# A change to a kernel

A Trainium2 kernel in Tile for eight cores. Each change is traced through the code before it is run; then its result is given, and at the end why.

## The inputs

From the reference program:

~~~python
D_MODEL = 1024
BATCH = 1
SEQ = 256
DEPTH = 2
ATTN_HEAD_DIM = 64
ATTN_HEADS = D_MODEL // 256
ATTN_V_DIM = 2 * ATTN_HEAD_DIM
ATTN_QK_WIDTH = ATTN_HEADS * 2 * ATTN_HEAD_DIM
ATTN_V_WIDTH = ATTN_HEADS * ATTN_V_DIM
Q_BLOCK = 128
ROPE_THETA = 10000.0
SSM_GROUP_CH = 16
SSM_GROUPS = D_MODEL // 32
SSM_WIDTH = SSM_GROUPS * SSM_GROUP_CH
SSM_STATE = 64
SSM_DT_MIN = 1e-3
SSM_DT_MAX = 1e-1
N_BRANCHES = 2
OFF_K = ATTN_QK_WIDTH
OFF_V = OFF_K + ATTN_QK_WIDTH
OFF_U = OFF_V + ATTN_V_WIDTH
OFF_G = OFF_U + SSM_WIDTH
IN_WIDTH = OFF_G + N_BRANCHES * D_MODEL
D_FF = 256 * ((8 * D_MODEL // 3 + 255) // 256)
N_EXPERTS = 8
TOP_K = 2
MOE_BLOCK = 256
RMS_EPS = 1e-6
kernel_name = "hybrid_diffattn_s5_moe_encoder"
~~~

The reference program's inputs, by name, type and shape, before any split over the cores:

~~~text
x: bfloat16 [1, 256, 1024]
norm_mix: bfloat16 [2, 1024]
w_in: bfloat16 [2, 1024, 4096]
attn_lambda: bfloat16 [2, 4, 64]
attn_subln: bfloat16 [2, 128]
ssm_lam_re: bfloat16 [2, 2, 32, 64]
ssm_lam_im: bfloat16 [2, 2, 32, 64]
ssm_log_dt: bfloat16 [2, 2, 32]
ssm_b_re: bfloat16 [2, 2, 32, 64, 16]
ssm_b_im: bfloat16 [2, 2, 32, 64, 16]
ssm_c_re: bfloat16 [2, 2, 32, 16, 64]
ssm_c_im: bfloat16 [2, 2, 32, 16, 64]
ssm_d: bfloat16 [2, 512]
w_glu: bfloat16 [2, 512, 512]
w_branch: bfloat16 [2, 2, 512, 1024]
w_out: bfloat16 [2, 1024, 1024]
norm_ffn: bfloat16 [2, 1024]
ffn_w1: bfloat16 [1, 1024, 2816]
ffn_w3: bfloat16 [1, 1024, 2816]
ffn_w2: bfloat16 [1, 2816, 1024]
moe_router: bfloat16 [1, 1024, 8]
moe_w1: bfloat16 [1, 8, 1024, 2816]
moe_w3: bfloat16 [1, 8, 1024, 2816]
moe_w2: bfloat16 [1, 8, 2816, 1024]
norm_final: bfloat16 [1024]
~~~

## The kernel

This version passes the check below. Parts that the changes do not touch are left out, as marked.

~~~python
import math
from collections import deque
from contextlib import ExitStack
import numpy as np
import ml_dtypes
import concourse.bass as bass
import concourse.tile as tile
from concourse import mybir
BF = mybir.dt.bfloat16
F32 = mybir.dt.float32
ALU = mybir.AluOpType
ACTF = mybir.ActivationFunctionType
AX = mybir.AxisListType
NK = 73
TWO_PI = 6.283185
MAGIC = 12582912.0
EPS = 1e-6
def input_shard_spec():
    ab = ("core_a", "core_b", "hbm")
    return {
        "x": (None, ab, None),
        "ssm_lam_re": (None, None, ab, None),
# ... lines 23 to 43 left out
    mult = np.zeros((4, NK), np.float32)
# ... lines 45 to 51 left out
    mult = np.broadcast_to(mult.reshape(-1), (128, 4 * NK))
# ... lines 53 to 61 left out
    rope = np.concatenate([cos, cos, -sin, sin], axis=1).astype(np.float32)
    rope = np.concatenate([rope, rope * 0.125], axis=0)
# ... lines 64 to 67 left out
def kernel(tc, ins, outs):
    nc = tc.nc
    V, A, G, S, P = nc.vector, nc.scalar, nc.gpsimd, nc.sync, nc.tensor
# ... lines 71 to 74 left out
    RG = [list(range(8))]
    W0, W1, W2, W3 = 2, 3, 6, 8
    with ExitStack() as st:
# ... lines 78 to 86 left out
        def mmps(shape, dt=F32, name="mm"):
            return ps.tile(shape, dt, name=name, tag="mm")
        xb = wk.tile([128, 256], BF, name="xb")
        S.dma_start(out=xb[:], in_=ins["x"].rearrange("o j (fq f) -> (o j fq) f", fq=4))
        cf = cst.tile([128, cf_np.shape[1]], F32, name="cf")
        cb = cst.tile([128, 384], BF, name="cb")
        A.preload_act_table(ACTF.Exp)
        onesf = wk.tile([128, 128], F32, name="onesf")
        V.memset(onesf[:], 1.0)
        neghalf = cst.tile([128, 1], F32, name="neghalf")
        V.memset(neghalf[:], -0.5)
        wd = cst.tile([128, 512], BF, name="wd")
# ... lines 99 to 101 left out
        G.affine_select(out=b3, in_=o3, pattern=[[-4, 32], [0, 4]], compare_op=ALU.is_ge, fill=0.0, base=0, channel_multiplier=1)
        G.affine_select(out=b3, in_=b3, pattern=[[4, 32], [0, 4]], compare_op=ALU.is_ge, fill=0.0, base=3, channel_multiplier=-1)
        G.affine_select(out=cb[:, 0:128], in_=onesf[:], pattern=[[-1, 128]], compare_op=ALU.is_equal, fill=0.0, base=0, channel_multiplier=1)
        econ = cst.tile([128, 1], F32, name="econ")
        G.memset(econ[:], math.e)
        def gain(src, name, eng=S):
            t = cst.tile([128, 256], BF, name=name)
            ap = src.rearrange("(fq f) -> fq f", fq=4)
            apb = bass.AP(ap.tensor, ap.offset, [[0, 32], [256, 4], [1, 256]])
            return t, (lambda: eng.dma_start(out=t[:], in_=apb))
# ... lines 112 to 114 left out
        dm = pd.tile([128, 512], F32, name="dm")
        def warm(n_):
            for i_ in range(n_):
                P.matmul(dm[:], wd[:, 0:128], wd[:], start=True, stop=True)
        def smps(shape, dt=F32, name="sm"):
            return pq.tile(shape, dt, name=name, tag="sm")
        raw = []
        def load_raw(l, go, go2):
            pr = wk.tile([8, 128], BF, name=f"pr{l}")
            ld = wk.tile([4, 2], BF, name=f"ld{l}")
            dd = wk.tile([2, 32], BF, name=f"dd{l}")
            bt = wk.tile([128, 2, 4, 16], BF, name=f"bt{l}")
            ct = wk.tile([64, 2, 128], BF, name=f"ct{l}")
            raw.append((pr, ld, dd, bt, ct))
            go(S.dma_start, out=pr[0:4, :], in_=ins["ssm_lam_re"][l].rearrange("d (pair g) p -> (d pair) (g p)", g=2))
            go(S.dma_start, out=pr[4:8, :], in_=ins["ssm_lam_im"][l].rearrange("d (pair g) p -> (d pair) (g p)", g=2))
            go(S.dma_start, out=ld[:], in_=ins["ssm_log_dt"][l].rearrange("d (pair g) -> (d pair) g", g=2))
            for ri, ncn in enumerate(("ssm_c_re", "ssm_c_im")):
                cs = ins[ncn][l].rearrange("d (pair g) h p -> g (d pair) h p", g=2)
                for g in range(2):
                    go2(S.dma_start, out=ct[:, ri, 64 * g:64 * g + 64], in_=cs[g])
            for ri, nb in enumerate(("ssm_b_re", "ssm_b_im")):
                go2(S.dma_start, out=bt[:, ri], in_=ins[nb][l].rearrange("d (pair g) p h -> (g p) (d pair) h", g=2))
            go2(S.dma_start, out=dd[:], in_=ins["ssm_d"][l].rearrange("(pair c) -> pair c", pair=2))
            go2(S.dma_start, out=lamt[l][:], in_=ins["attn_lambda"][l].partition_broadcast(128))
            if l == 0:
                go2(S.dma_start, out=subln[:], in_=ins["attn_subln"].rearrange("l e -> e l"), allow_slow_non_contiguous=True)
        lamt = [cst.tile([128, 4, 64], BF, name=f"lamt{l}") for l in range(2)]
        subln = cst.tile([128, 2], BF, name="subln")
        raw_late = []
        load_raw(0, lambda f, **k: f(**k), lambda f, **k: raw_late.append((f, k)))
        xn_r = [exb.tile([128, 8, 256], BF, name=f"xn_r{i}") for i in range(2)]
        rs_r = [exb.tile([128, 8, 256], BF, name=f"rs_r{i}") for i in range(2)]
        a_r = [exb.tile([128, 8, 128], BF, name="a_r")] * 2
        s_r = [exb.tile([128, 4, 256], BF, name="s_r")] * 2
        h_r = xn_r[1][:].rearrange("p a f -> p (a f)")
        g_r = exb.tile([128, 2], F32, name="g_r")
# ... lines 152 to 156 left out
        sems = list(cc.sems)
        def exchange(dst, src, dst_tile, **pat):
            sem = sems.pop(0)
            inc = cc.remote_dma_broadcast_einops(dst, src, remote_sem=sem, **pat)
            return lambda: cc.wait_inc(sem, inc, acquire=[dst_tile[:]])
        pid = S.partition_id()
        head = pid // 2
        half = pid % 2
        SYNC = mybir.DependencyInfo(mybir.DependencyClass.Sync, mybir.DependencyReason.DATA)
        pending = deque()
        def release(n, marker):
            for _ in range(n):
                if pending:
                    d = pending.popleft()()
                    tc.add_manual_dep(d.ins, marker.ins.name, SYNC, reason="load window")
        def defer(fn, *a, **k):
            pending.append(lambda: fn(*a, **k))
        NC1, NC2 = 256, 256 + 4 * NK + 128
        xcur = wk.tile([128, 256], F32, name="x0", tag="xcur", bufs=2)
        blk = cf[:, 0:128]
        mult = cf[:, NC1:NC1 + 4 * NK].rearrange("p (c k) -> p c k", c=4)
# ... lines 178 to 180 left out
        rk = cst.tile([128, 2, 128], F32, name="ropek")
        rq = cst.tile([128, 128], F32, name="ropeq")
        def load_win(l, go):
            w = ovl.tile([128, 8, 704], BF, name=f"win{l}", offset=0)
            src = ins["w_in"][l].rearrange("(k p) c -> p k c", p=128)
            go[0](S.dma_start, out=w[:, :, 0:64], in_=src[:, :, bass.ds(1536 + pid * 64, 64)])
            for k in range(2):
                go[1 + k](S.dma_start, out=w[:, 4 * k:4 * k + 4, 64:192], in_=src[:, 4 * k:4 * k + 4, bass.ds(512 + head * 128, 128)])
            if l == 0:
                go[3](S.dma_start, out=rk[:], in_=rope_d[0:256, :].rearrange("(t p) c -> p t c", p=128))
            go[3](S.dma_start, out=w[:, :, 320:448], in_=src[:, :, bass.ds(head * 128, 128)])
            if l == 0:
                go[3](S.dma_start, out=rq[:], in_=rope_d[bass.ds(half * 128 + 256, 128), :])
            go[3](S.dma_start, out=w[:, :, 192:320], in_=src[:, :, bass.ds(1024 + head * 128, 128)])
            go[4](S.dma_start, out=w[:, :, 448:576], in_=src[:, :, bass.ds(2048 + pid * 128, 128)])
            go[5](S.dma_start, out=w[:, :, 576:704], in_=src[:, :, bass.ds(3072 + pid * 128, 128)])
            return w
        def now(f, **k):
            f(**k)
        def u_now(f, **k):
            f(**k)
        def k_now(f, **k):
            f(**k)
            for f_, k_ in raw_late[:8]:
                f_(**k_)
            for f_, k_ in raw_late[8:]:
                raw_defer.append((f_, k_))
        raw_defer = []
        win = [load_win(0, [u_now, k_now, defer, defer, defer, defer]), None]
        def load_mix(l, go):
            def T(shape, name, o):
                return ovl.tile(shape, BF, name=f"{name}{l}", offset=11264 + o)
# ... lines 213 to 216 left out
            wgp = ovl.tile([128, 4, 4, 128], BF, name=f"wgp{l}", offset=36864)
# ... lines 218 to 225 left out
            def perm():
                for k in range(4):
                    G.tensor_copy(out=wgp[:, :, k].rearrange("p a (R x) -> p a R x", x=16),
                                  in_=wg[:].rearrange("p a (R k x) -> p a k R x", k=4, x=16)[:, :, k])
            return wgp, wb0, wb1, wo, perm
        for f_, k_ in raw_defer:
            defer(f_, **k_)
        mixw = [load_mix(0, defer), None]
        wr = cst.tile([128, 8, 8], F32, name="wr")
        wrb = wk.tile([128, 8, 8], BF, name="wrb")
        f1 = ovl.tile([128, 8, 352], BF, name="f1", offset=19456)
        f3 = ovl.tile([128, 8, 352], BF, name="f3", offset=19456 + 5632)
        f2 = ovl.tile([128, 3, 1024], BF, name="f2", offset=19456 + 11264)
        load_raw(1, defer, defer)
        for i, (nm, l) in enumerate((("norm_ffn", 0), ("norm_mix", 1))):
            t_, ld_ = gain(ins[nm][l], f"g{nm}{l}")
            (g_ffn if i == 0 else g_mix)[l] = t_
            pending.append(ld_)
        defer(S.dma_start, out=f1[:], in_=ins["ffn_w1"][0].rearrange("(k p) f -> p k f", p=128))
        defer(S.dma_start, out=f3[:], in_=ins["ffn_w3"][0].rearrange("(k p) f -> p k f", p=128))
        defer(S.dma_start, out=f2[:, 0:2], in_=ins["ffn_w2"][0, 0:256].rearrange("(k p) d -> p k d", p=128))
        defer(S.dma_start, out=f2[0:96, 2], in_=ins["ffn_w2"][0, 256:352])
        defer(S.dma_start, out=cf[:, NC2:], in_=cf_d[:, NC2:])
        defer(S.dma_start, out=cb[:, 128:384], in_=cb_d[:, 128:384])
        defer(S.dma_start, out=wrb[:], in_=ins["moe_router"][0].rearrange("(k p) e -> p k e", p=128))
        g_ffn[1], ld_ = gain(ins["norm_ffn"][1], "gffn1")
        pending.append(ld_)
        g_fin, ld_ = gain(ins["norm_final"], "gfin")
        pending.append(ld_)
        WINDOWS = dict(mixA0=32, mixB0=4, rs0=2, ag1=8, rs1=5, mixA1=12, mixB1=3, rs2=3)
        def insert(at, fn):
            tail = [pending.popleft() for _ in range(at)]
            rest = list(pending)
            pending.clear()
            pending.extend(tail)
            r = fn()
            pending.extend(rest)
            return r
        m1 = big.tile([128, 11, 8, 256], BF, name="m1", offset=0)
        m3a = big.tile([128, 5, 8, 256], BF, name="m3a", offset=45056)
        m3b = None
        mview = [ins[nm][0, 0].rearrange("(k p) (j c) -> j p k c", p=128, c=256) for nm in ("moe_w1", "moe_w3")]
        def load_m(i, j):
            t = m1[:, j] if i == 0 else (m3a[:, j] if j < 5 else m3b[:, j - 5])
            return S.dma_start(out=t, in_=mview[i][j])
        for j in range(11):
            defer(load_m, 0, j)
            defer(load_m, 1, j)
        def rstd_of(ssum_ps, n, name):
            ms = wk.tile([128, 1], F32, name="ms" + name, tag="ms", bufs=2)
            V.tensor_scalar(out=ms[:], in0=ssum_ps, scalar1=1.0 / n, scalar2=EPS, op0=ALU.mult, op1=ALU.add)
            r = wk.tile([128, 1], F32, name="rs" + name, tag="rstd", bufs=2)
            G.tensor_tensor(out=r[:], in0=ms[:], in1=neghalf[:], op=ALU.pow)
            return r
        def norm_rstd(x, name, hook=lambda i: None, w0=W0, w1=W1):
            sq = wk.tile([128, 256], F32, name="sq" + name, tag="sq", bufs=1)
            ss = wk.tile([128, 1], F32, name="ss" + name, tag="ss", bufs=2)
            A.activation(out=sq[:], in_=x[:], func=ACTF.Square, accum_out=ss[:])
            hook(0)
            warm(w0)
            pt = smps([128, 1], name="pt" + name)
            P.matmul(pt[:], blk, ss[:], start=True, stop=True)
            r = rstd_of(pt[:], 1024.0, name)
            hook(1)
            warm(w1)
            return r
        def norm_ag(x, g, dst, name, hook=lambda i: None, w0=W0, w1=W1, w2=W2):
            r = norm_rstd(x, name, hook, w0, w1)
            xn = wk.tile([128, 256], BF, name="xn" + name, tag="xn", bufs=2)
            V.scalar_tensor_tensor(out=xn[:], in0=x[:], scalar=r[:], in1=g[:], op0=ALU.mult, op1=ALU.mult)
            pt = smps([128, 2, 32, 4], BF, name="tp" + name)
            for dd in range(2):
                P.transpose(pt[:, dd].rearrange("p j q -> p (j q)"), xn[:, dd * 128:(dd + 1) * 128], identb)
            hook(2)
            pay = wk.tile([128, 4, 2, 32], BF, name="pay" + name, tag="pay", bufs=2)
            mk_ = V.tensor_copy(out=pay[:], in_=pt[:].rearrange("p d j q -> p q d j"))
# ... lines 302 to 304 left out
        def rs_send(psums, scale, dst, name, scale_ap=None):
            part = wk.tile([128, 2, 4, 256], BF, name="part" + name, tag="part")
            for t in range(2):
                for n in range(2):
                    o = part[:, t, 2 * n:2 * n + 2].rearrange("p a b -> p (a b)")
                    sc = scale if scale_ap is None else scale_ap[:, t:t + 1]
                    if n == 0:
                        A.activation(out=o, in_=psums[t][n], func=ACTF.Copy, scale=sc)
                    else:
                        mk_ = V.tensor_scalar(out=o, in0=psums[t][n], scalar1=sc, scalar2=None, op0=ALU.mult)
            exchange(dst[:], part[:].rearrange("p t q f -> p (t q) f"), dst,
                     rearrange="R (S q) tf f -> S (q tf) R f", sizes=dict(q=16))()
            return mk_
        def rs_pre(x, name):
            acc = smps([128, 256], name="acc" + name)
            P.matmul(acc[:], identf, x[:], start=True, stop=False)
            return acc
        def rs_recv(acc, src, name):
            for r in range(8):
                P.matmul(acc[:], identb, src[:, r], start=False, stop=(r == 7))
            xn = wk.tile([128, 256], F32, name="x" + name, tag="xcur", bufs=2)
            V.tensor_copy(out=xn[:], in_=acc[:])
            return xn, acc
        mxst = ExitStack()
        wx = mxst.enter_context(tc.sbuf_pool(name="wx", bufs=1))
        smz = wx.tile([128, 2, 4, 4, 32], BF, name="smz")
        V.memset(smz[:], 0.0)
        caz = ovl.tile([128, 2, 4, 8, 32], BF, name="caz", offset=40960)
        V.memset(caz[:], 0.0)
        eyb = cst.tile([128, 128], BF, name="eyb")
        def bc(ap, shape):
            return ap.broadcast_to(shape)
        lams = [None, None]
        def pexp(o, i, shape):
            G.tensor_tensor(out=o, in0=econ[:].broadcast_to(shape) if len(shape) == 2 else econ[:].unsqueeze(2).broadcast_to(shape), in1=i, op=ALU.pow)
        def lam_prep(l):
            t = wx.tile([128, 2, 64], F32, name=f"lamp{l}", tag="lamp")
            V.tensor_tensor(out=t[:], in0=lamt[l][:, 0:4:2], in1=lamt[l][:, 1:4:2], op=ALU.mult)
            r = wx.tile([128, 2], F32, name=f"lamr{l}", tag="lamr")
            V.reduce_sum(out=r[:], in_=t[:], axis=AX.X)
            e = wx.tile([128, 2], F32, name=f"lame{l}", tag="lame")
            if l == 0:
                A.activation(out=e[:], in_=r[:], func=ACTF.Exp)
            else:
                pexp(e[:], r[:], [128, 2])
            lams[l] = e
        def lam_fin(l):
            e = lams[l]
            nl = cst.tile([128, 1], F32, name=f"nlam{l}")
            V.tensor_tensor(out=nl[:], in0=e[:, 1:2], in1=e[:, 0:1], op=ALU.subtract)
            V.tensor_scalar(out=nl[:], in0=nl[:], scalar1=-(0.8 - 0.6 * math.exp(-0.3 * l)), scalar2=None, op0=ALU.add)
            lams[l] = nl
        def s5_prep(l, out, wp):
            pr, ld, dd, bt, ct = raw[l]
            n = f"s5_{l}_"
            ldx = wp.tile([4, 2, 64], BF, name=n + "ldx")
            V.tensor_copy(out=ldx[:], in_=bc(ld[:].unsqueeze(2), [4, 2, 64]))
            tp = smps([128, 16], BF, name=n + "tp")
            P.transpose(tp[:, 0:8], pr[:], identb[0:8, 0:8])
            P.transpose(tp[:, 8:12], ldx[:].rearrange("p g q -> p (g q)"), identb[0:4, 0:4])
            par = wp.tile([128, 12], F32, name=n + "par")
            V.tensor_copy(out=par[:], in_=tp[:, 0:12])
            lre, lim, ldt = par[:, 0:4], par[:, 4:8], par[:, 8:12]
            dt = wp.tile([128, 4], F32, name=n + "dt")
            A.activation(out=dt[:], in_=ldt, func=ACTF.Exp)
            yield
            nn = wp.tile([128, 4], F32, name=n + "nn")
            n2 = wp.tile([128, 4], F32, name=n + "n2")
            V.tensor_tensor(out=nn[:], in0=lre, in1=lre, op=ALU.mult)
            V.tensor_tensor(out=n2[:], in0=lim, in1=lim, op=ALU.mult)
            V.tensor_tensor(out=nn[:], in0=nn[:], in1=n2[:], op=ALU.add)
            V.reciprocal(out=nn[:], in_=nn[:])
            yield
            rt = wp.tile([128, 2, 4], F32, name=n + "rt")
            V.tensor_tensor(out=rt[:, 0], in0=lre, in1=dt[:], op=ALU.mult)
            V.scalar_tensor_tensor(out=rt[:, 1], in0=lim, scalar=1.0 / (2 * math.pi), in1=dt[:], op0=ALU.mult, op1=ALU.mult)
            mg = wp.tile([128, 4, 9], F32, name=n + "mg")
            V.tensor_tensor(out=mg[:], in0=bc(rt[:, 0].unsqueeze(2), [128, 4, 9]), in1=mult[:, :, 0:9], op=ALU.mult)
            mge = wp.tile([128, 4, 9], F32, name=n + "mge")
            A.activation(out=mge[:], in_=mg[:], func=ACTF.Exp)
            if l == 0:
                A.preload_act_table(ACTF.Sin)
            ua = wp.tile([128, 2, 4, NK], F32, name=n + "ua")
            ua_at = wp.last
            V.tensor_tensor(out=ua[:, 1], in0=bc(rt[:, 1].unsqueeze(2), [128, 4, NK]), in1=mult, op=ALU.mult)
            rr = wp.tile([128, 2, 4, NK], F32, name=n + "rr")
            yield
# ... lines 392 to 395 left out
            trigs = wp.tile([128, 2, 4, 9], F32, name=n + "trig")
            A.activation(out=trigs[:], in_=rr[:, :, :, 0:9], func=ACTF.Sin, scale=TWO_PI)
            V.tensor_tensor(out=rr[:, :, :, 9:73], in0=ua[:, :, :, 9:73], in1=rr[:, :, :, 9:73], op=ALU.subtract)
            cps = smps([128, 2, 64], BF, name=n + "cps")
            for ri in range(2):
                P.transpose(cps[:, ri], ct[:, ri], identb[0:64, 0:64])
            cT = wp.tile([128, 2, 4, 16], F32, name=n + "cT")
            cv = cps[:].rearrange("p r (c h) -> p r c h", h=16)
            A.activation(out=cT[:], in_=cv, func=ACTF.Copy)
            trigb = wx.tile([128, 2, 4, 64], BF, name=n + "trigb", tag="trigb")
            A.activation(out=trigb[:], in_=rr[:, :, :, 9:73], func=ACTF.Sin, scale=TWO_PI)
            A.preload_act_table(ACTF.Silu if l else ACTF.Exp)
            lrn = wp.tile([128, 2, 4], F32, name=n + "lrn")
            V.tensor_tensor(out=lrn[:, 0], in0=lre, in1=nn[:], op=ALU.mult)
            V.tensor_tensor(out=lrn[:, 1], in0=lim, in1=nn[:], op=ALU.mult)
            yield
            pw = wp.tile([128, 2, 4, 9], F32, name=n + "pw")
            for ri in range(2):
                V.tensor_tensor(out=pw[:, ri], in0=mge[:], in1=trigs[:, ri], op=ALU.mult)
            m2 = wp.tile([128, 4, 4, 8, 16], F32, name=n + "m2")
            def prod(eng, o, a, pwv, k0, nk):
                eng.tensor_tensor(out=o, in0=bc(a.unsqueeze(2), [128, 4, nk, 16]),
                                  in1=bc(pwv[:, :, k0:k0 + nk].unsqueeze(3), [128, 4, nk, 16]), op=ALU.mult)
            prod(G, m2[:, 0], cT[:, 0], pw[:, 0], 0, 8)
            V.tensor_scalar(out=pw[:, 0, :, 8], in0=pw[:, 0, :, 8], scalar1=-1.0, scalar2=None, op0=ALU.add)
            am = pw[:, :, :, 8]
            ww = wp.tile([128, 2, 4], F32, name=n + "ww")
            t1 = wp.tile([128, 4, 4], F32, name=n + "t1")
# ... lines 424 to 428 left out
            wq = wp.tile([128, 2, 4, 4], F32, name=n + "wq")
            q = wp.tile([128, 4, 4, 4], F32, name=n + "q")
            wwb = bc(ww[:].unsqueeze(3), [128, 2, 4, 4])
            V.tensor_tensor(out=q[:, 0:2], in0=wwb, in1=pw[:, :, :, 0:4], op=ALU.mult)
            V.tensor_tensor(out=q[:, 2:4], in0=wwb, in1=pw[:, ::-1, :, 0:4], op=ALU.mult)
# ... lines 434 to 436 left out
            m = wp.tile([128, 4, 4, 4, 16], F32, name=n + "m", at=ua_at)
            sm = smz
            def comb(eng, ri, i, op):
                for g in range(2):
                    hp = slice(64 * g, 64 * g + 64)
                    eng.tensor_tensor(out=sm[hp, ri, :, :, 16 * g:16 * g + 16], in0=m[hp, i], in1=m[hp, i + 1], op=op)
            prod(G, m[:, 2], bt[:, 0], wq[:, 1], 0, 4)
            prod(G, m[:, 3], bt[:, 1], wq[:, 0], 0, 4)
            prod(V, m[:, 0], bt[:, 0], wq[:, 0], 0, 4)
            prod(V, m[:, 1], bt[:, 1], wq[:, 1], 0, 4)
            comb(V, 0, 0, ALU.subtract)
            comb(V, 1, 2, ALU.add)
            prod(G, m2[:, 1], cT[:, 1], pw[:, 1], 0, 8)
            prod(G, m2[:, 2], cT[:, 0], pw[:, 1], 0, 8)
            prod(G, m2[:, 3], cT[:, 1], pw[:, 0], 0, 8)
            lam_prep(l)
            rho = wp.tile([128, 2, 4], F32, name=n + "rho")
            V.tensor_tensor(out=rho[:, 0], in0=mge[:, :, 8], in1=mge[:, :, 8], op=ALU.mult)
            V.tensor_tensor(out=rho[:, 1], in0=rho[:, 0], in1=rho[:, 0], op=ALU.mult)
            yield
            sw = wx.tile([128, 2, 4, 128], BF, name=n + "sw", tag="sw")
            for ri in range(2):
                tps = mmps([128, 4, 128], BF, name=n + f"tps{ri}")
                for c in range(4):
                    P.transpose(tps[:, c], sm[:, ri, c].rearrange("p b h -> p (b h)"), identb)
                if ri == 0:
                    A.activation(out=sw[:, ri], in_=tps[:], func=ACTF.Copy)
                else:
                    V.tensor_copy(out=sw[:, ri], in_=tps[:])
            dx = wp.tile([2, 4, 32], BF, name=n + "dx")
            V.tensor_copy(out=dx[:], in_=bc(dd[:].unsqueeze(1), [2, 4, 32]))
            tpd = smps([128, 2], BF, name=n + "tpd")
            P.transpose(tpd[:], dx[:].rearrange("p g q -> p (g q)"), identb[0:2, 0:2])
            dcol = wp.tile([128, 2], F32, name=n + "dcol")
            V.tensor_copy(out=dcol[:], in_=tpd[:])
            dg = wp.tile([128, 2, 128], BF, name=n + "dg")
            for pair in range(2):
                G.tensor_scalar(out=dg[:, pair], in0=identf, scalar1=dcol[:, pair:pair + 1], scalar2=None, op0=ALU.mult)
            d0 = wx.tile([128, 4, 64], F32, name=n + "d0", tag="d0")
            A.activation(out=d0[:], in_=bc(rho[:, 1].unsqueeze(2), [128, 4, 64]), func=ACTF.Copy)
            G.memset(d0[:, :, 0:1], 0.0)
            out.update(sw=sw, trigb=trigb, d0=d0)
            yield
            ca = caz
            cac = wp.tile([128, 2, 4, 8, 16], BF, name=n + "cac", at=ua_at)
            V.tensor_tensor(out=cac[:, 0], in0=m2[:, 0], in1=m2[:, 1], op=ALU.subtract)
            yield
            V.scalar_tensor_tensor(out=cac[:, 1].rearrange("p a b c -> p (a b c)"), in0=m2[:, 2].rearrange("p a b c -> p (a b c)"), scalar=-1.0,
                                   in1=m2[:, 3].rearrange("p a b c -> p (a b c)"), op0=ALU.mult, op1=ALU.subtract)
            for ri in range(2):
                for g in range(2):
                    hp = slice(64 * g, 64 * g + 64)
                    if ri == 0:
                        G.tensor_copy(out=ca[hp, ri, :, :, 16 * g:16 * g + 16], in_=cac[hp, ri])
                    else:
                        A.activation(out=ca[hp, ri, :, :, 16 * g:16 * g + 16], in_=cac[hp, ri], func=ACTF.Copy)
            yield
            fg = mmps([128, 2, 4, 32], name=n + "fg")
            for pair in range(2):
# ... lines 496 to 505 left out
            tt = wx.tile([128, 2, 4, 32], BF, name=n + "tt", tag="tt")
            A.activation(out=tt[:], in_=fg[:], func=ACTF.Copy)
            out.update(ca=ca, tt=tt)
        class Scratch:
            def __init__(self, base, size):
                self.off, self.end = base, base + size
            def tile(self, shape, dt, name, at=None):
                nb = int(np.prod(shape[1:])) * (2 if dt == BF else 4)
                nb = (nb + 31) // 32 * 32
                if at is None:
                    at = self.off
                    self.off += nb
                    assert self.off <= self.end, (self.off, self.end)
                t = big.tile(shape, dt, name=name, offset=at)
                self.last = at
                return t
        def start_prep(l):
            s5w[l] = {}
            return s5_prep(l, s5w[l], Scratch(45056 + 5 * 4096, 6 * 4096))
        def pump(g, k):
            if g is None:
                return
            for _ in range(k):
                if next(g, 0) == 0:
                    return
# ... lines 531 to 533 left out
        def hook0(i):
            if i == 0:
                A.dma_start(out=cf[:, NC1:NC2], in_=cf_d[:, NC1:NC2])
                G.affine_select(out=identf, in_=onesf[:], pattern=[[-1, 128]], compare_op=ALU.is_equal, fill=0.0, base=0, channel_multiplier=1)
            else:
                pump(gen0, 1)
        mk_ag0 = norm_ag(xb, g_mix[0], xn_r[0], "mix0", hook0, 0, 0, 8)
        G.tensor_copy(out=eyb[:].rearrange("p (i c) -> p i c", i=4), in_=ey)
        pump(gen0, 5)
        V.tensor_copy(out=xcur[:], in_=xb[:])
        def mixer(l, x, mk0, gen=None):
            with tc.sbuf_pool(name=f"mx{l}", bufs=1) as wm:
                return mixer_(l, x, wm, mk0, gen)
        def mixer_(l, x, wm, mk0, gen):
            n = f"L{l}_"
            X = xn_r[2 * l]
            w = win[l]
            wg, wb0, wb1, wo = mixw[l][:4]
            sp = s5w[l]
            release(WINDOWS[f"mixA{l}"], mk0)
            def mov(k):
                return X[:, :, k * 32:(k + 1) * 32]
            xk = wk.tile([128, 8, 256], BF, name=n + "xk", tag="part")
# ... lines 557 to 566 left out
            u = wm.tile([128, 2, 64], BF, name=n + "u", tag="u")
            A.activation(out=u[:], in_=ups[:], func=ACTF.Copy)
            pump(gen, 1)
            if l == 0:
                warm(2)
            kp = mmps([128, 2, 128], name=n + "kp")
            for t in range(2):
                for k in range(8):
                    P.matmul(kp[:, t], xk[:, k, t * 128:(t + 1) * 128], w[:, k, 64:192], start=(k == 0), stop=(k == 7))
            vv = wm.tile([128, 2, 128], BF, name=n + "vv", tag="vv")
            kq = wm.tile([128, 3, 128], BF, name=n + "kq", tag="kq")
            t1 = wm.tile([128, 3, 2, 64], BF, name=n + "rt1", tag="rt1")
            t2 = wm.tile([128, 3, 2, 64], BF, name=n + "rt2", tag="rt2")
            def rope(src, cs, o, nt):
                s4 = src.rearrange("p t (c e) -> p t c e", c=2)
                V.tensor_tensor(out=t1[:, o:o + nt], in0=s4, in1=bc(cs[:, :, 0:64].unsqueeze(2), [128, nt, 2, 64]), op=ALU.mult)
                for h in range(2):
                    V.tensor_tensor(out=t2[:, o:o + nt, :, 32 * h:32 * h + 32], in0=s4[:, :, :, 32 - 32 * h:64 - 32 * h],
                                    in1=bc(cs[:, :, 64 + 32 * h:96 + 32 * h].unsqueeze(2), [128, nt, 2, 32]), op=ALU.mult)
                V.tensor_tensor(out=kq[:, o:o + nt], in0=t1[:, o:o + nt].rearrange("p t c e -> p t (c e)"),
                                in1=t2[:, o:o + nt].rearrange("p t c e -> p t (c e)"), op=ALU.add)
            qp = mmps([128, 128], name=n + "qp")
            for k in range(8):
                P.matmul(qp[:], xk[:, k, bass.ds(phalf * 128, 128)], w[:, k, 320:448], start=(k == 0), stop=(k == 7))
            rope(kp[:], rk[:], 0, 2)
            pump(gen, 1)
            sps = mmps([128, 2, 2, 2, 64], name=n + "sps")
            for ri in range(2):
                for d in range(2):
                    for pair in range(2):
                        uu = u[:, pair] if d == 0 else u[:, pair, ::-1]
                        P.matmul(sps[:, ri, d, pair], sp["sw"][:, ri, d * 2 + pair], uu, start=True, stop=True)
            rope(qp[:].unsqueeze(1), rq[:].unsqueeze(1), 2, 1)
            tp = smps([128, 3, 128], BF, name=n + "kqT")
            for i in range(3):
                P.transpose(tp[:, i], kq[:, i], identb)
            kqT = wm.tile([128, 3, 128], BF, name=n + "kqTs", tag="kqT")
            A.activation(out=kqT[:], in_=tp[:], func=ACTF.Copy)
            vp = mmps([128, 2, 128], name=n + "vp")
            for t in range(2):
                for k in range(8):
                    P.matmul(vp[:, t], xk[:, k, t * 128:(t + 1) * 128], w[:, k, 192:320], start=(k == 0), stop=(k == 7))
            A.activation(out=vv[:], in_=vp[:], func=ACTF.Copy)
            trigb = sp["trigb"]
            sv = sps[:].rearrange("p r d pair i -> p r (d pair) i")
            zc = wm.tile([128, 2, 4, 64], F32, name=n + "zc", tag="zc")
            zs = wm.tile([128, 2, 4, 64], F32, name=n + "zs", tag="zs")
            zi = wm.tile([128, 2, 4, 64], F32, name=n + "zi", tag="zi")
# ... lines 615 to 620 left out
            xs = wm.tile([128, 2, 4, 66], BF, name=n + "xs", tag="xs")
            G.memset(xs[:, :, :, 0:1], 0.0)
            pump(gen, 1)
            pt = wm.tile([128, 2, 256], BF, name=n + "p", tag="p")
            mx = wm.tile([128, 2], F32, name=n + "mx", tag="mx")
            den = wm.tile([128, 2], F32, name=n + "den", tag="den")
# ... lines 627 to 633 left out
            def gates(g):
                for k in range(8):
                    P.matmul(gp[:, g], w[:, k, 448 + 128 * g:576 + 128 * g], mov(k), start=(k == 0), stop=(k == 7))
            gates(0)
            for c in range(2):
                V.tensor_reduce(out=mx[:, c:c + 1], in_=scs[c][:], axis=AX.X, op=ALU.max, negate=True)
                A.activation(out=pt[:, c], in_=scs[c][:], func=ACTF.Exp, bias=mx[:, c:c + 1], accum_out=den[:, c:c + 1])
            pump(gen, 1)
            wT = wm.tile([128, 2, 2, 128], BF, name=n + "wT", tag="wT")
            for c in range(2):
                wtp = smps([128, 2, 128], BF, name=n + f"wtp{c}")
                for i in range(2):
                    P.transpose(wtp[:, i], pt[:, c, i * 128:(i + 1) * 128], identb)
                A.activation(out=wT[:, c], in_=wtp[:], func=ACTF.Copy)
            op = smps([128, 2, 128], name=n + "op")
            for c in range(2):
                for t in range(2):
                    P.matmul(op[:, c], wT[:, c, t], vv[:, t], start=(t == 0), stop=(t == 1))
            gates(1)
            if l == 0:
                win[1] = insert(3, lambda: load_win(1, [defer] * 6))
            pump(gen, 99)
            A.preload_act_table(ACTF.Gelu)
            lam_fin(l)
            nlam = lams[l]
            lam_init = 0.8 - 0.6 * math.exp(-0.3 * l)
            sg = cst.tile([128, 1], F32, name=f"sg{l}")
            G.tensor_scalar(out=sg[:], in0=subln[:, l:l + 1], scalar1=1.0 - lam_init, scalar2=None, op0=ALU.mult)
            mixw[l][4]()
            z = wm.tile([128, 2, 4, 64], BF, name=n + "z", tag="z")
            for ri in range(2):
                V.tensor_tensor_scan(out=z[:, ri].rearrange("p c i -> p (c i)"), data0=sp["d0"][:].rearrange("p c i -> p (c i)"),
                                     data1=zi[:, ri].rearrange("p c i -> p (c i)"), initial=0.0, op0=ALU.mult, op1=ALU.add)
            th = wm.tile([128, 2, 256], BF, name=n + "th", tag="th")
            yc = wm.tile([128, 2, 4, 64], BF, name=n + "yc", tag="yc")
            ys = wm.tile([128, 2, 4, 64], BF, name=n + "ys", tag="ys")
# ... lines 670 to 674 left out
            V.tensor_tensor(out=xs[:, 1, :, 1:65], in0=yc[:, 1], in1=ys[:, 0], op=ALU.add)
            pump(gen, 99)
            yp = mmps([64, 4, 64], name=n + "yp")
            for ps_ in range(2):
                for pair in range(2):
                    for i in range(4):
                        o = yp[32 * pair:32 * pair + 32, i]
                        tpz = (0, 32 * pair)
                        if ps_ == 0:
                            P.matmul(o, sp["tt"][:, pair, i], u[:, pair], start=(i == 0), stop=False, tile_position=tpz)
                        P.matmul(o, sp["ca"][:, ps_, pair, 4 + i], xs[:, ps_, pair, 0:64], start=False, stop=False, tile_position=tpz)
                        P.matmul(o, sp["ca"][:, ps_, 2 + pair, 4 + i], xs[:, ps_, 2 + pair, 0:64][:, ::-1], start=False, stop=(ps_ == 1 and i == 3), tile_position=tpz)
            V.reciprocal(out=den[:], in_=den[:])
            cl = wm.tile([128, 1], F32, name=n + "cl", tag="cl")
            V.tensor_tensor(out=cl[:], in0=den[:, 1:2], in1=nlam[:], op=ALU.mult)
            o1 = wm.tile([128, 128], F32, name=n + "o1", tag="o1")
            V.tensor_scalar(out=o1[:], in0=op[:, 1], scalar1=cl[:], scalar2=None, op0=ALU.mult)
            V.scalar_tensor_tensor(out=o1[:], in0=op[:, 0], scalar=den[:, 0:1], in1=o1[:], op0=ALU.mult, op1=ALU.add)
            osq = wm.tile([128, 128], F32, name=n + "osq", tag="osq")
            oss = wm.tile([128, 1], F32, name=n + "oss", tag="oss")
            A.activation(out=osq[:], in_=o1[:], func=ACTF.Square, accum_out=oss[:])
            sb = wm.tile([64, 64, 4], BF, name=n + "sb", tag="sb")
            A.activation(out=sb[:].rearrange("p i k -> p k i"), in_=yp[:], func=ACTF.Gelu)
            r = rstd_of(oss[:], 128.0, n + "a")
            ws = exchange(s_r[l][:], sb[:].rearrange("p i k -> p (i k)"), s_r[l], repeat="R (k x) f -> S (R x) k f", sizes=dict(k=4))
            ab = wm.tile([128, 128], BF, name=n + "ab", tag="ab")
            V.tensor_scalar(out=ab[:], in0=o1[:], scalar1=r[:], scalar2=None, op0=ALU.mult)
            atp = smps([128, 128], BF, name=n + "atp")
            P.transpose(atp[:], ab[:], identb)
            aT = wm.tile([128, 128], BF, name=n + "aT", tag="aT")
            mka = V.tensor_scalar(out=aT[:], in0=atp[:], scalar1=sg[:], scalar2=None, op0=ALU.mult)
            wa = exchange(a_r[l][:], aT[:], a_r[l], repeat="R p f -> S p R f")
            A.activation(out=th[:], in_=gp[:], func=ACTF.Tanh, scale=0.5)
            G.tensor_scalar(out=th[:, 0], in0=th[:, 0], scalar1=2.0, scalar2=2.0, op0=ALU.mult, op1=ALU.add)
            G.tensor_scalar(out=th[:, 1], in0=th[:, 1], scalar1=1.0, scalar2=None, op0=ALU.add)
            warm(3)
            release(WINDOWS[f"mixB{l}"], mka)
            ws()
            tg = wm.tile([128, 4, 256], BF, name=n + "tg", tag="zc")
            s2 = wm.tile([128, 4, 256], BF, name=n + "s2", tag="zs")
            ba = mmps([128, 256], name=n + "ba")
            m01 = wm.tile([128, 2, 256], F32, name=n + "m0", tag="zi")
            m0, m1_ = m01[:, 0], m01[:, 1]
            for k in range(4):
                zp = mmps([128, 256], name=n + f"zp{k}")
                for k2 in range(4):
                    P.matmul(zp[:], wg[:, k2, k], s_r[l][:, k2], start=(k2 == 0), stop=(k2 == 3))
                A.activation(out=tg[:, k], in_=zp[:], func=ACTF.Tanh, scale=0.5)
                V.scalar_tensor_tensor(out=s2[:, k], in0=tg[:, k], scalar=1.0, in1=s_r[l][:, k], op0=ALU.add, op1=ALU.mult)
                if k == 1:
# ... lines 725 to 733 left out
            mm = wm.tile([128, 256], BF, name=n + "mm", tag="mmg")
# ... lines 735 to 742 left out
        mk_rs0 = mixer(0, xcur, mk_ag0, gen0)
        mixw[1] = insert(5, lambda: load_mix(1, defer))
        release(WINDOWS["rs0"], mk_rs0)
        acc_ = rs_pre(xcur, "L0_mx")
        warm(2)
        gen = start_prep(1)
        pump(gen, 2)
        warm(W3)
        x1, x1p = rs_recv(acc_, rs_r[0], "L0_mx")
        fst = ExitStack()
        fp_ = fst.enter_context(tc.sbuf_pool(name="ffp", bufs=1))
        mk_ag1 = norm_ag(x1p, g_ffn[0], xn_r[1], "ffn0")
        release(WINDOWS["ag1"], mk_ag1)
        pump(gen, 4)
        X = xn_r[1]
        hm = fp_.tile([128, 3, 256], BF, name="hm")
        for f in range(3):
# ... lines 760 to 765 left out
            tb = fp_.tile([128, 256], BF, name=f"ftb{f}", tag="ftb", bufs=2)
            A.activation(out=tb[0:fw], in_=pa[0:fw], func=ACTF.Silu)
            V.tensor_tensor(out=hm[0:fw, f], in0=tb[0:fw], in1=pb[0:fw], op=ALU.mult)
            if f < 2:
                pump(gen, 1)
        outp = [[None, None], [None, None]]
        for t in range(2):
# ... lines 773 to 778 left out
        mk_rs1 = rs_send(outp, 1.0, rs_r[1], "f2")
        A.preload_act_table(ACTF.Exp)
        release(WINDOWS["rs1"], mk_rs1)
        acc_ = rs_pre(x1, "f2")
        pump(gen, 2)
        warm(W3)
        x2, x2p = rs_recv(acc_, rs_r[1], "f2")
        fst.close()
        mk_ag2 = norm_ag(x2p, g_mix[1], xn_r[2], "mix1")
        pump(gen, 99)
        m3b = big.tile([128, 6, 8, 256], BF, name="m3b", offset=45056 + 5 * 4096)
        mk_rs2 = mixer(1, x2, mk_ag2)
        A.preload_act_table(ACTF.Silu)
        acc_ = rs_pre(x2, "L1_mx")
        warm(W3)
        mxst.close()
        wo_ = st.enter_context(tc.sbuf_pool(name="wo_", bufs=1))
        m2w = ovl.tile([128, 4, 22, 256], BF, name="m2w", offset=0)
        w2v = ins["moe_w2"][0, 0].rearrange("(f p) (dq c) -> dq p f c", p=128, c=256)
        for dq in range(4):
            for f in (0, 11):
                defer(S.dma_start, out=m2w[:, dq, f:f + 11], in_=w2v[dq][:, f:f + 11])
        release(WINDOWS["rs2"], mk_rs2)
        V.tensor_copy(out=wr[:], in_=wrb[:])
        mo = [mmps([128, 2, 256], name=f"mo_{i}") for i in range(3)]
# ... lines 804 to 807 left out
        hb = wo_.tile([128, 256], BF, name="hb")
        V.scalar_tensor_tensor(out=hb[:], in0=x3p[:], scalar=r[:], in1=g_ffn[1][:], op0=ALU.mult, op1=ALU.mult)
        wh = exchange(xn_r[1][:], hb[:], xn_r[1], repeat="R (q tf) f -> S (R q) tf f", sizes=dict(q=16))
        hf = wo_.tile([128, 256], F32, name="hf")
        V.scalar_tensor_tensor(out=hf[:], in0=x3[:], scalar=r[:], in1=g_ffn[1][:], op0=ALU.mult, op1=ALU.mult)
        hT = wo_.tile([128, 4, 2, 32], F32, name="hT")
        pt = smps([128, 2, 32, 4], F32, name="hTp")
        for dd in range(2):
            P.transpose(pt[:, dd].rearrange("p j q -> p (j q)"), hf[:, dd * 128:(dd + 1) * 128], identf)
        V.tensor_copy(out=hT[:], in_=pt[:].rearrange("p d j q -> p q d j"))
# ... lines 818 to 821 left out
        lgs = wo_.tile([16, 2, 8], F32, name="lgs")
        V.tensor_copy(out=lgs[:], in_=lg[:])
        tops = wo_.tile([16, 2, 8], F32, name="tops")
        for t in range(2):
            V.max(out=tops[:, t], in_=lgs[:, t])
        msum = wo_.tile([16, 2, 1], F32, name="msum")
        V.tensor_tensor(out=msum[:], in0=tops[:, :, 0:1], in1=tops[:, :, 1:2], op=ALU.add)
        ga = wo_.tile([16, 2, 8], F32, name="ga")
        V.scalar_tensor_tensor(out=ga[:], in0=bc(msum[:], [16, 2, 8]), scalar=-0.5, in1=lgs[:], op0=ALU.mult, op1=ALU.add)
        gt = wo_.tile([16, 2, 8], F32, name="gt")
        A.activation(out=gt[:], in_=ga[:], func=ACTF.Tanh)
        gm = wo_.tile([16, 2, 8], F32, name="gm")
        V.tensor_tensor(out=gm[:], in0=lgs[:], in1=bc(tops[:, :, 1:2], [16, 2, 8]), op=ALU.is_ge)
        gg = wo_.tile([16, 2, 8], F32, name="gg")
# ... lines 836 to 840 left out
        mk = wo_.tile([128, 2], BF, name="mk")
        V.tensor_scalar(out=mk[:], in0=g_r[:], scalar1=0.0, scalar2=None, op0=ALU.is_gt)
# ... lines 843 to 848 left out
        mkf = wo_.tile([128, 2], F32, name="mkf")
        V.tensor_scalar(out=mkf[:], in0=g_r[:], scalar1=0.0, scalar2=None, op0=ALU.is_gt)
        cnti = wo_.tile([1, 2], mybir.dt.int32, name="cnti")
        V.tensor_scalar(out=cnti[0:1, 0:1], in0=pp[0:1, 2:3], scalar1=1.0, scalar2=None, op0=ALU.max)
        pos = wo_.tile([128, 3], F32, name="poss")
        V.tensor_copy(out=pos[:], in_=pp[:])
        def load_reg(i, mxv):
            rg = P.shape_register(i)
            P.move_shape([rg], [[(1, P.value_load(cnti[0:1, i:i + 1], min_val=1, max_val=mxv))]])
            return rg
        sel = wo_.tile([128, 2, 256], BF, name="sel")
        for t in range(2):
            V.tensor_scalar(out=sel[:, t], in0=iota, scalar1=pos[:, t:t + 1], scalar2=mkf[:, t:t + 1], op0=ALU.is_equal, op1=ALU.mult)
        V.tensor_scalar(out=pos[0:1, 2:3], in0=pos[0:1, 2:3], scalar1=128.0, scalar2=511.0, op0=ALU.is_gt, op1=ALU.mult)
        V.tensor_scalar(out=cnti[0:1, 1:2], in0=pos[0:1, 2:3], scalar1=1.0, scalar2=None, op0=ALU.add)
        rn = load_reg(0, 256)
        xe = wo_.tile([128, 8, 256], BF, name="xe")
# ... lines 866 to 873 left out
        selT = wo_.tile([128, 2, 2, 128], BF, name="selT")
        gs = wo_.tile([128, 2], F32, name="gs")
        he = wo_.tile([128, 22, 256], BF, name="he")
        def wsl(f, k):
            j, h = f // 2, (f % 2) * 128
            a = m1[:, j, k, h:h + 128]
            b = m3a[:, j, k, h:h + 128] if j < 5 else m3b[:, j - 5, k, h:h + 128]
            return a, b
        for f in range(22):
# ... lines 883 to 886 left out
            tb = wo_.tile([128, 256], BF, name=f"mtb{f}", tag="ftb", bufs=2)
# ... lines 888 to 897 left out
        ye = wo_.tile([128, 2, 1024], BF, name="ye")
        outp = [[None, None], [None, None]]
        def finish_db(db, yt):
            tpp = smps([128, 2, 128], BF, name=f"ytp{db}")
            for c in range(2):
                P.transpose(tpp[:, c], yt[:, c * 128:(c + 1) * 128], identb)
            if db % 2 == 0:
                V.tensor_copy(out=ye[:, :, db * 128:(db + 1) * 128], in_=tpp[:])
            else:
                A.activation(out=ye[:, :, db * 128:(db + 1) * 128], in_=tpp[:], func=ACTF.Copy)
        def combine(nn):
            for t in range(2):
                o = mmps([128, 512], name=f"mo{t}{nn}")
                for c in range(2):
                    om, ym = o[:], ye[:, c, nn * 512:(nn + 1) * 512]
                    if c == 1:
                        om, ym = om.shape_from_register(rc), ym.shape_from_register(rc)
                    P.matmul(om, selT[:, c, t], ym, start=(c == 0), stop=(c == 1))
                outp[t][nn] = o[:]
        prev = None
        for db in range(8):
# ... lines 919 to 921 left out
            yt = wo_.tile([128, 256], BF, name=f"yt{db}", tag="yt", bufs=2)
# ... lines 923 to 938 left out
        ob = wo_.tile([128, 256], BF, name="ob")
        V.scalar_tensor_tensor(out=ob[:], in0=x4p[:], scalar=r[:], in1=g_fin[:], op0=ALU.mult, op1=ALU.mult)
# ... lines 941 to 943 left out
~~~

## The check

Each version is built for the chip and then run in the instruction-level simulator with its race detector on. The run must end, and the outputs must be finite and agree with the reference within bounds. A version can fail by a data race, a semaphore race, a deadlock, NaN or inf, wrong values, a read of memory that it has not written, or a refusal by the build. The simulator fills memory that was never written with NaN and refuses most reads of bytes that still belong to an earlier tile. Tile gives a tile its slot at its first write; tiles of one tag take their slots in the order in which the code first writes them, while other ready work may be reordered; a deadlock over slots is found when the kernel is built.

## Change 1, to the kernel above

~~~diff
--- before.py
+++ after.py
@@ -252,7 +252,7 @@
         pending.append(ld_)
         g_fin, ld_ = gain(ins["norm_final"], "gfin")
         pending.append(ld_)
-        WINDOWS = dict(mixA0=32, mixB0=4, rs0=2, ag1=8, rs1=5, mixA1=12, mixB1=3, rs2=3)
+        WINDOWS = dict(mixA0=31, mixB0=5, rs0=2, ag1=8, rs1=5, mixA1=12, mixB1=3, rs2=3)
         def insert(at, fn):
             tail = [pending.popleft() for _ in range(at)]
             rest = list(pending)
@@ -339,9 +339,10 @@
             G.tensor_tensor(out=o, in0=econ[:].broadcast_to(shape) if len(shape) == 2 else econ[:].unsqueeze(2).broadcast_to(shape), in1=i, op=ALU.pow)
         def lam_prep(l):
             t = wx.tile([128, 2, 64], F32, name=f"lamp{l}", tag="lamp")
-            V.tensor_tensor(out=t[:], in0=lamt[l][:, 0:4:2], in1=lamt[l][:, 1:4:2], op=ALU.mult)
+            G.tensor_tensor(out=t[:], in0=lamt[l][:, 0:4:2], in1=lamt[l][:, 1:4:2], op=ALU.mult)
             r = wx.tile([128, 2], F32, name=f"lamr{l}", tag="lamr")
-            V.reduce_sum(out=r[:], in_=t[:], axis=AX.X)
+            for i in range(2):
+                A.activation(out=t[:, i], in_=t[:, i], func=ACTF.Copy, accum_out=r[:, i:i + 1])
             e = wx.tile([128, 2], F32, name=f"lame{l}", tag="lame")
             if l == 0:
                 A.activation(out=e[:], in_=r[:], func=ACTF.Exp)
@@ -442,17 +443,19 @@
                     eng.tensor_tensor(out=sm[hp, ri, :, :, 16 * g:16 * g + 16], in0=m[hp, i], in1=m[hp, i + 1], op=op)
             prod(G, m[:, 2], bt[:, 0], wq[:, 1], 0, 4)
             prod(G, m[:, 3], bt[:, 1], wq[:, 0], 0, 4)
+            dx = wp.tile([2, 4, 32], BF, name=n + "dx")
+            G.tensor_copy(out=dx[:], in_=bc(dd[:].unsqueeze(1), [2, 4, 32]))
             prod(V, m[:, 0], bt[:, 0], wq[:, 0], 0, 4)
             prod(V, m[:, 1], bt[:, 1], wq[:, 1], 0, 4)
             comb(V, 0, 0, ALU.subtract)
             comb(V, 1, 2, ALU.add)
+            rho = wp.tile([128, 2, 4], F32, name=n + "rho")
+            G.tensor_tensor(out=rho[:, 0], in0=mge[:, :, 8], in1=mge[:, :, 8], op=ALU.mult)
+            G.tensor_tensor(out=rho[:, 1], in0=rho[:, 0], in1=rho[:, 0], op=ALU.mult)
+            lam_prep(l)
             prod(G, m2[:, 1], cT[:, 1], pw[:, 1], 0, 8)
             prod(G, m2[:, 2], cT[:, 0], pw[:, 1], 0, 8)
             prod(G, m2[:, 3], cT[:, 1], pw[:, 0], 0, 8)
-            lam_prep(l)
-            rho = wp.tile([128, 2, 4], F32, name=n + "rho")
-            V.tensor_tensor(out=rho[:, 0], in0=mge[:, :, 8], in1=mge[:, :, 8], op=ALU.mult)
-            V.tensor_tensor(out=rho[:, 1], in0=rho[:, 0], in1=rho[:, 0], op=ALU.mult)
             yield
             sw = wx.tile([128, 2, 4, 128], BF, name=n + "sw", tag="sw")
             for ri in range(2):
@@ -463,12 +466,10 @@
                     A.activation(out=sw[:, ri], in_=tps[:], func=ACTF.Copy)
                 else:
                     V.tensor_copy(out=sw[:, ri], in_=tps[:])
-            dx = wp.tile([2, 4, 32], BF, name=n + "dx")
-            V.tensor_copy(out=dx[:], in_=bc(dd[:].unsqueeze(1), [2, 4, 32]))
             tpd = smps([128, 2], BF, name=n + "tpd")
             P.transpose(tpd[:], dx[:].rearrange("p g q -> p (g q)"), identb[0:2, 0:2])
             dcol = wp.tile([128, 2], F32, name=n + "dcol")
-            V.tensor_copy(out=dcol[:], in_=tpd[:])
+            A.activation(out=dcol[:], in_=tpd[:], func=ACTF.Copy)
             dg = wp.tile([128, 2, 128], BF, name=n + "dg")
             for pair in range(2):
                 G.tensor_scalar(out=dg[:, pair], in0=identf, scalar1=dcol[:, pair:pair + 1], scalar2=None, op0=ALU.mult)
@@ -486,7 +487,7 @@
             for ri in range(2):
                 for g in range(2):
                     hp = slice(64 * g, 64 * g + 64)
-                    if ri == 0:
+                    if ri == 0 or g == 0:
                         G.tensor_copy(out=ca[hp, ri, :, :, 16 * g:16 * g + 16], in_=cac[hp, ri])
                     else:
                         A.activation(out=ca[hp, ri, :, :, 16 * g:16 * g + 16], in_=cac[hp, ri], func=ACTF.Copy)
@@ -577,9 +578,11 @@
             kq = wm.tile([128, 3, 128], BF, name=n + "kq", tag="kq")
             t1 = wm.tile([128, 3, 2, 64], BF, name=n + "rt1", tag="rt1")
             t2 = wm.tile([128, 3, 2, 64], BF, name=n + "rt2", tag="rt2")
-            def rope(src, cs, o, nt):
+            def rope(src, cs, o, nt, hook=None):
                 s4 = src.rearrange("p t (c e) -> p t c e", c=2)
                 V.tensor_tensor(out=t1[:, o:o + nt], in0=s4, in1=bc(cs[:, :, 0:64].unsqueeze(2), [128, nt, 2, 64]), op=ALU.mult)
+                if hook:
+                    hook()
                 for h in range(2):
                     V.tensor_tensor(out=t2[:, o:o + nt, :, 32 * h:32 * h + 32], in0=s4[:, :, :, 32 - 32 * h:64 - 32 * h],
                                     in1=bc(cs[:, :, 64 + 32 * h:96 + 32 * h].unsqueeze(2), [128, nt, 2, 32]), op=ALU.mult)
@@ -588,8 +591,7 @@
             qp = mmps([128, 128], name=n + "qp")
             for k in range(8):
                 P.matmul(qp[:], xk[:, k, bass.ds(phalf * 128, 128)], w[:, k, 320:448], start=(k == 0), stop=(k == 7))
-            rope(kp[:], rk[:], 0, 2)
-            pump(gen, 1)
+            rope(kp[:], rk[:], 0, 2, lambda: pump(gen, 1))
             sps = mmps([128, 2, 2, 2, 64], name=n + "sps")
             for ri in range(2):
                 for d in range(2):
@@ -645,21 +647,24 @@
                 for i in range(2):
                     P.transpose(wtp[:, i], pt[:, c, i * 128:(i + 1) * 128], identb)
                 A.activation(out=wT[:, c], in_=wtp[:], func=ACTF.Copy)
+            pump(gen, 99)
+            A.preload_act_table(ACTF.Gelu)
             op = smps([128, 2, 128], name=n + "op")
             for c in range(2):
                 for t in range(2):
                     P.matmul(op[:, c], wT[:, c, t], vv[:, t], start=(t == 0), stop=(t == 1))
             gates(1)
             if l == 0:
-                win[1] = insert(3, lambda: load_win(1, [defer] * 6))
-            pump(gen, 99)
-            A.preload_act_table(ACTF.Gelu)
+                win[1] = insert(4, lambda: load_win(1, [defer] * 6))
             lam_fin(l)
             nlam = lams[l]
             lam_init = 0.8 - 0.6 * math.exp(-0.3 * l)
             sg = cst.tile([128, 1], F32, name=f"sg{l}")
             G.tensor_scalar(out=sg[:], in0=subln[:, l:l + 1], scalar1=1.0 - lam_init, scalar2=None, op0=ALU.mult)
             mixw[l][4]()
+            V.reciprocal(out=den[:], in_=den[:])
+            cl = wm.tile([128, 1], F32, name=n + "cl", tag="cl")
+            V.tensor_tensor(out=cl[:], in0=den[:, 1:2], in1=nlam[:], op=ALU.mult)
             z = wm.tile([128, 2, 4, 64], BF, name=n + "z", tag="z")
             for ri in range(2):
                 V.tensor_tensor_scan(out=z[:, ri].rearrange("p c i -> p (c i)"), data0=sp["d0"][:].rearrange("p c i -> p (c i)"),
@@ -684,9 +689,6 @@
                             P.matmul(o, sp["tt"][:, pair, i], u[:, pair], start=(i == 0), stop=False, tile_position=tpz)
                         P.matmul(o, sp["ca"][:, ps_, pair, 4 + i], xs[:, ps_, pair, 0:64], start=False, stop=False, tile_position=tpz)
                         P.matmul(o, sp["ca"][:, ps_, 2 + pair, 4 + i], xs[:, ps_, 2 + pair, 0:64][:, ::-1], start=False, stop=(ps_ == 1 and i == 3), tile_position=tpz)
-            V.reciprocal(out=den[:], in_=den[:])
-            cl = wm.tile([128, 1], F32, name=n + "cl", tag="cl")
-            V.tensor_tensor(out=cl[:], in0=den[:, 1:2], in1=nlam[:], op=ALU.mult)
             o1 = wm.tile([128, 128], F32, name=n + "o1", tag="o1")
             V.tensor_scalar(out=o1[:], in0=op[:, 1], scalar1=cl[:], scalar2=None, op0=ALU.mult)
             V.scalar_tensor_tensor(out=o1[:], in0=op[:, 0], scalar=den[:, 0:1], in1=o1[:], op0=ALU.mult, op1=ALU.add)
~~~

### Trace

1. Hunks in order.
 - `WINDOWS`: `mixA0` 32→31, `mixB0` 4→5 (the `pending` queue).
 - `lam_prep`: product goes V→G; `reduce_sum` becomes two ScalarE `Copy` activations in place on `t` with `accum_out=r[:, i:i+1]`.
 - `s5_prep`: `dx` moves earlier, V→G; `rho` and `lam_prep(l)` move ahead of three G `prod` calls, `rho` V→G.
 - `dcol`: V→A, reading PSUM `tpd`.
 - `ca` copies: the `ri == 1, g == 0` half goes A→G.
 - `rope`: new `hook` argument; `pump(gen, 1)` now sits between the `t1` and `t2` writes (touches `mm` PSUM order).
 - `pump(gen, 99)` and the Gelu preload move ahead of `op`; `insert(3` becomes `insert(4`.
 - `den` reciprocal and `cl` move ahead of the scan.

2. Queue counts. Does any load change place in `pending` or fall behind its reader? Before `load_mix`, `load_win(0)` defers one K half, `rk`, Q, `rq`, V and two gate loads, which is 7; `raw_late` has 4 `ct` + 2 `bt` + `dd` + `lamt` + `subln` = 9, of which `raw_late[8:]` leaves `subln`, giving 8. `load_mix` adds M (partly left out). `load_raw(1)` adds 3 + 4 + 2 + 1 + 1 = 11, gains 2, f1/f3/f2 4, `cf`, `cb`, `wrb`, `gffn1`, `gfin` 5: 30 + M. The old split was 32 released, 3 kept, then win1; so 35, which with M = 5 is exactly through `gfin`. The new split is 31 + 4 = 35. The global order is identical.

3. After `mixB0`: old 32 + 4 = 36, new 31 + 5 = 36. Both release the first entry of win1 there, and later windows start at the same entry. The only load that moves is entry 32, from the `mixA0` marker to the `mixB0` marker. With M = 5, entries 27 to 32 are f1, f3, f2, f2, `cf[:, NC2:]`, `cb[:, 128:384]`; so entry 32 is `cb[:, 128:384]`. Who reads it? Its definition is in left-out `_consts`; printed mixer lines use only `identb`, for which `cb[:, 0:128]` is built by `affine_select`. The load is traced in mixer 0 before `ws()`, far ahead of the router code. Entry 24 at the latest is `lamt[1]`, still inside 31. No printed reader is overtaken; the left-out mixer lines cannot be seen.

4. win1 against win0 in `ovl` at offset 0: could the load land while `gates(1)` still reads `w`? `insert` still runs after `gates(1)` is traced, so the new tile's first write follows every traced reader of the old bytes, except any in left-out lines, which do not move. Its first entry is still released by `mixB0`. Closed.

5. `lam_prep` engines. `G.tensor_tensor` reads bf16 `lamt` in SBUF and writes F32 `t` in SBUF; GpSimd's ban concerns PSUM, which is absent here. Shape: `0:4:2` gives [128, 2, 64], matching `t`. `lamt[0]` is loaded by `raw_late[:8]` (its eighth entry) and `lamt[1]` by step 3.

6. The accumulate. Must `r` be zeroed, or does the second activation add onto the first? Trip i=0 reads `t[:, 0]` and writes `r[:, 0:1]`; trip i=1 writes `r[:, 1:2]`. The Trainium skill (ScalarE activation tables) describes the accumulator output as the sum of the fp32 results along the free dim. Kernel code agrees that a fresh destination needs no seed: `ss` in `norm_rstd` is never zeroed before `accum_out=ss[:]`, and `den[:, c:c + 1]` is filled by columns likewise. All of `t` and `r` is F32, so no low-precision sum arises. In-place use is elementwise over identical addresses. Both columns are written before `Exp` or `pexp` reads `r`.

7. Tables: `Copy` is filler in every set, and for l=0 the `Exp` of `e` comes after `A.preload_act_table(... ACTF.Exp)` as before. For l=1 `pexp` on G waits for A, which waits for an earlier G product: G→A→G, all in program order, so no cycle. `lame` has one slot; l=1's `e` waits for `lam_fin(0)`, traced in mixer 0 before `start_prep(1)`.

8. Scratch offsets. Does moving `dx` before `rho` overlap anything or overflow? `dx` is 4·32·2 = 256 bytes, `rho` 32; both were successive after `m2` and remain so, swapped: the running `self.off` total is unchanged. `ua_at` was captured earlier, so `m` and `cac` keep their place, and `wp.last` is not reread. `dx` reads `dd`, loaded in `raw_late[:8]` or entry 23. `rho` reads `mge`, written by A several stages earlier, and nothing rewrites `mge` (the minus one goes to `pw`). Its second G instruction reads the first's output; Tile orders that RAW, and the partitions agree core by core.

9. `dcol`: ScalarE reading bf16 from PSUM is legal at element alignment, and the output is SBUF F32. `tpd` is written by the transpose just before. It is [128, 2], as is `dcol`.

10. `ca`: trips (0,0), (0,1), (1,0) on G, (1,1) on A. Sources `cac[hp, ri]` and destination `caz` are SBUF; the trips write disjoint partition/column blocks. `cac[:, 1]` is written by V first; Tile carries the dependency. Zero blocks of `caz` stay from the memset.

11. The hook. Which stage runs between `t1` and `t2`? Yields: after dt, nn, rr (twice), lrn, ww, wq, rho, d0, cac[0], ca, so eleven. If `norm_ag` calls hook 1 (via `norm_rstd`) and hook 2, two stages go, then `pump(gen0, 5)` reaches the seventh; the pump after `u` reaches the eighth; the hook then runs the stage after `rho`, with `sw` and `d0`. That allocates two `mm` tiles, `tps0` and `tps1`, while `kp` still has unread columns for `t2`. Can `tps0` or `tps1` wait for `kp`'s slot while `t2` waits for it?

12. The first-write order of `mm` tiles is kp, qp, tps0, tps1, sps both before and after: `qp`'s matmuls precede `rope`, `sps` follows it. `combine` keeps four `mmps` tiles in `outp`, so the tag has at least four slots, and kp, qp, tps0, tps1 fit together. Moreover `t2` needs only `kp`, `rk` and its own buffer; `tps0` is drained to `sw` by A and `tps1` by V, and neither needs `t2`. `rk` is entry 2 of the queue. `t1` and `t2` are separate tiles, so the interruption leaves the values alone. For l=1 `gen` is None and `pump` returns; the query call has `hook=None`.

13. Early `pump(gen, 99)` and Gelu: in mixer 0 it runs the last stage, `fg` and `tt`, now ahead of `op`, and printed A instructions using Exp (`pt`) come before. The final `pump(gen, 99)` remains. `op` still follows both `wtp` tiles in tag `sm`.

14. `den`: both columns come from the `accum_out` loop traced above, so the reciprocal has its input; `o1` reads `den[:, 0:1]` after the reciprocal in both versions. `cl` needs `nlam`, set by `lam_fin(l)` just above. No printed line between old and new places reads raw `den`; lines 670–674 are left out and concern the `yc`/`ys` products by their neighbours.

15. Next is the `Copy` accumulate into `r`, closed by the column-wise pattern of `den`. The counts 31 + 4 + … keep the load order. No fault is found, so the forecast is that the version passes.

Verdict before the run: it passes the check (chance of passing: 90 in 100).

### Result

The version passed the check.

## Why change 1 passed

A near version read memory that it had not written, or went out of bounds:

~~~text
concourse.bass_interp.WorkerFailure: Worker process crashed during simulation: 1 (exit code 1), 2 (exit code 1), 3 (exit code 1), 4 (exit code 1), 5 (exit code 1), 6 (exit code 1), 7 (exit code 1), 8 (exit code 1)
Worker 1 raised RuntimeError: Attempt to read data for sbuf tensor f2_185 (id: 42) accessed memory that's uninitialized
(The other workers' errors are in this exception's `raised`, and on stderr.)
~~~

From that version to this one:

~~~diff
--- before.py
+++ after.py
@@ -656,5 +656,5 @@
             gates(1)
             if l == 0:
-                win[1] = insert(3, lambda: load_win(1, [defer] * 6))
+                win[1] = insert(4, lambda: load_win(1, [defer] * 6))
             lam_fin(l)
             nlam = lams[l]
~~~

The place most easily broken is the splice of `load_win(1)` into `pending`. `release` pops a fixed count, so a load's position decides whether it is issued before its reader. `mixA0=31` leaves one more old load in the queue, and `insert(4` carries it ahead of the window: 31 + 4 = 35, as 32 + 3 before. The following `mixB0=5` again ends at 36.

The printed lines queue 30 + M loads before the expert weights, M being `load_mix`'s. The last `f2` load is number 25 + M. The near run's message, an uninitialized read of `f2_185`, fits M = 10: `f2[0:96, 2]` is number 35, the very load that `insert(3` pushes behind the window.

There it stands behind 34 old loads, 7 window loads and 10 mixer loads, at 52. `mixA0` to `ag1` release 31 + 5 + 2 + 8 = 46, and `rs1` only 51, so the FFN's second matmuls (left out) likely read it unloaded. In this version it goes out in `mixB0`. The kernel before the change was protected by `mixA0=32` with `insert(3`. The rule, that position in `pending` decides, comes from the code.

On a chip. No chip run of this version is shown, and a pass in the simulator leaves that open.

The trace in hindsight. The forecast was right. Step 2 decided it: 31 + 4 = 35 and "The global order is identical". Its guess "with M = 5 is exactly through `gfin`" is false: the near message fits M = 10, so number 35 is the last `f2` load. Step 3's "entry 32 is `cb[:, 128:384]`" is false: it is the `f1` load, still issued before the FFN. Step 3's "Entry 24 at the latest is `lamt[1]`" should be 29, and step 8's "entry 23" for `dd` should be 28; both stay inside 31. Step 15 ranked the writes inside `rope` riskiest and named the counts, on which the splice rests, only last. Steps 11 and 14 leaned on left-out lines; the pass settles the `kp` doubt, a deadlock over slots, for the build, and the `den` doubt for the simulator only.

To carry over. When a release count over a deferred-load queue changes, recount the splice index with it, and check that the last old load before the splice is still released ahead of its reader.
